# A change to a kernel

A Trainium2 kernel in raw Bass. Each change is traced through the code before it is run; then its result is given, and at the end why.

## The inputs

From the reference program:

~~~python
D_MODEL = 1024
BATCH = 1
SEQ = 1024
DEPTH = 2
RET_HEADS = 4
RET_DK = 128
RET_DV = 256
RET_CHUNK = 128
RET_QK_W = RET_HEADS * RET_DK
RET_V_W = RET_HEADS * RET_DV
DN_HEADS = 8
DN_DK = 128
DN_DV = 128
DN_CHUNK = 64
DN_QK_W = DN_HEADS * DN_DK
DN_V_W = DN_HEADS * DN_DV
CONV_K = 4
CONV_W = 2 * DN_QK_W + DN_V_W
ROPE_BASE = 10000.0
EPS = 1e-6
SPLITS = (RET_QK_W, RET_QK_W, RET_V_W, RET_V_W,
          DN_QK_W, DN_QK_W, DN_V_W, DN_V_W, DN_HEADS, DN_HEADS,
          D_MODEL, D_MODEL)
IN_W = sum(SPLITS)
kernel_name = "hybrid_retention_gated_deltanet_parallel"
_drawn_inputs = setup_inputs
def setup_inputs(seed: int = 0) -> dict:
    key = jax.random.key(seed)
    ks = jax.random.split(key, 12)
    f32 = jnp.float32
    x = jax.random.normal(ks[0], (BATCH, SEQ, D_MODEL), f32)
    norm_gain = 1.0 + 0.02 * jax.random.normal(ks[1], (DEPTH, D_MODEL), f32)
    w_in = jax.random.normal(ks[2], (DEPTH, D_MODEL, IN_W), f32) * D_MODEL ** -0.5
    conv_w = jax.random.normal(ks[3], (DEPTH, CONV_K, CONV_W), f32) * CONV_K ** -0.5
    a_log = jnp.log(jax.random.uniform(ks[4], (DEPTH, DN_HEADS), f32, 1.0, 16.0))
    dt = jnp.exp(jax.random.uniform(ks[5], (DEPTH, DN_HEADS), f32, np.log(1e-3), np.log(1e-1)))
    dt_bias = dt + jnp.log(-jnp.expm1(-dt))
    dn_norm_gain = 1.0 + 0.02 * jax.random.normal(ks[6], (DEPTH, DN_DV), f32)
    w_up_ret = jax.random.normal(ks[7], (DEPTH, RET_V_W, D_MODEL), f32) * RET_V_W ** -0.5
    w_up_dn = jax.random.normal(ks[8], (DEPTH, DN_V_W, D_MODEL), f32) * DN_V_W ** -0.5
    w_out = jax.random.normal(ks[9], (DEPTH, D_MODEL, D_MODEL), f32) * D_MODEL ** -0.5
    final_gain = 1.0 + 0.02 * jax.random.normal(ks[10], (D_MODEL,), f32)
    return {"x": x, "norm_gain": norm_gain, "w_in": w_in, "conv_w": conv_w, "a_log": a_log,
            "dt_bias": dt_bias, "dn_norm_gain": dn_norm_gain, "w_up_ret": w_up_ret,
            "w_up_dn": w_up_dn, "w_out": w_out, "final_gain": final_gain}
def setup_inputs(seed=0):
    import zlib
    import numpy as np
    out = dict(_drawn_inputs(seed))
    spreads = {}
    factors = {'dn_norm_gain': 6.295, 'final_gain': 2.92}
    for name, (base, spread) in spreads.items():
        noise = np.random.default_rng([zlib.crc32(name.encode()), seed]).standard_normal(out[name].shape)
        drawn = base * np.exp(spread * noise) if base else spread * noise
        out[name] = __import__('jax').numpy.asarray(drawn.astype(out[name].dtype))
    for name, factor in factors.items():
        out[name] = (out[name] * factor).astype(out[name].dtype)
    return out
~~~

## The kernel

This version passes the check below. Parts that the changes do not touch are left out, as marked.

~~~python
from contextlib import ExitStack
import numpy as np
import concourse.bass as bass
from concourse import mybir
F32 = mybir.dt.float32
F32R = mybir.dt.float32r
ALU = mybir.AluOpType
ACT = mybir.ActivationFunctionType
P = 128
D_MODEL, SEQ, DEPTH = 1024, 1024, 2
KT = D_MODEL // P
HALF = 512
NHALF = SEQ // HALF
CPH = HALF // P
NCH = SEQ // P
RH, RDV = 4, 256
DH = 8
# ... lines 18 to 23 left out
BA0, GR0, GD0 = 7168, 7184, 8208
# ... lines 25 to 33 stand in the diff
C_ALL = 11 * P
# ... lines 35 to 39 left out
        self.sem, self.per = handle, per
    def after(self, t, k):
        return t * self.per + (self.per + k)
def constants():
# ... lines 44 to 54 left out
    rope = np.stack([np.concatenate([cos, cos]), np.concatenate([-sin, sin])], 1).astype(np.float32)
    ret = np.zeros((RH, P, 2 * P + 2), np.float64)
    for h in range(RH):
        lg = np.log1p(-(2.0 ** (-5 - h)))
        ret[h, :, 0:P] = np.where(col >= row, np.exp(np.maximum(col - row, 0) * lg), 0) * DK ** -0.5
        ret[h, :, P:2 * P] = np.exp((col + 1.0) * lg)
# ... lines 61 to 67 stand in the diff
        if n < len(LEVELS) - 1:
# ... lines 69 to 72 left out
    s += [7, ("o_back",)]
# ... lines 74 to 80 stand in the diff
        else:
# ... lines 82 to 98 left out
    for n, x in enumerate(steps):
        out.append(x)
        if x[0] == "fill":
# ... lines 102 to 110 stand in the diff
                    if i == 4:
# ... lines 112 to 120 left out
def build(nc, x, norm_gain, w_in, conv_w, a_log, dt_bias, dn_gain, w_up_ret, w_up_dn, w_out, final_gain,
          masks, rope, ret, out):
    ctx = ExitStack()
    with ctx:
        def sb(name, shape, dt=F32):
            return ctx.enter_context(nc.sbuf_tensor(name, shape, dt))
        def signal(name, per):
            s = Signal(ctx.enter_context(nc.semaphore(name)), per)
            signals.append(s)
            return s
        def plain(name):
            return ctx.enter_context(nc.semaphore(name))
        signals = []
        act_hi = sb("act_hi", [P, KT, SEQ], F32R)
        act_lo = sb("act_lo", [P, KT, SEQ], F32R)
        o_all = sb("o_all", [P, KT, SEQ])
# ... lines 137 to 144 left out
        dngh = sb("dngh", [P, 1])
        negh = sb("negh", [P, 16])
        arena_at = -(-nc.sbuf_base // 32) * 32
        arena = sb("arena", [P, ARENA])
# ... lines 149 to 162 left out
        def ar(name, shape, dt=F32):
            n = int(np.prod(shape[1:]))
            a = place["at"]
            place["at"] = a + n
            assert place["at"] <= ARENA, (name, place)
            if dt is F32:
                v = arena[:, a:a + n]
                if len(shape) == 3:
                    v = v.rearrange("p (a b) -> p a b", a=shape[1])
                if len(shape) == 4:
                    v = v.rearrange("p (a b c) -> p a b c", a=shape[1], b=shape[2])
                return v
            return nc.alloc_sbuf_tensor_at(name, shape, dt, offset=arena_at + 4 * a)
# ... lines 176 to 180 left out
        sz = ar("sz", [P, SEQ])
# ... lines 182 to 192 left out
        on = ar("on", [P, CPH, P])
# ... lines 194 to 197 left out
        rope_t = ar("rope_t", [P, 2, SEQ])
# ... lines 199 to 213 left out
# ... lines 214 to 221 stand in the diff
        ssq = ar("ssq", [P, SEQ])
# ... lines 223 to 237 left out
        dense_ps = ctx.enter_context(nc.psum_tensor("dense_ps", [P, 2, HALF], F32))
        wk = [ctx.enter_context(nc.psum_tensor(f"work{n}", [P, HALF], F32)) for n in range(6)]
        def chunks(bank):
# ... lines 241 to 247 stand in the diff
# ... lines 248 to 257 left out
        dense_ok = [signal("dense_done0", 1), signal("dense_done1", 1)]
        dense_free = [signal("dense_free0", 1), signal("dense_free1", 1)]
# ... lines 260 to 266 left out
        n_lo = [signal("norm_lo_even", KT // 2), signal("norm_lo_odd", KT // 2)]
# ... lines 268 to 274 left out
        conv_s = signal("conv_steps", 24)
# ... lines 276 to 279 left out
        gt_st = [signal("gate_stored0", 32), signal("gate_stored1", 32)]
# ... lines 281 to 300 left out
# ... lines 301 to 306 stand in the diff
# ... lines 307 to 312 left out
# ... lines 313 to 323 stand in the diff
        xn_ok = signal("x_new", 2)
        xn_st = signal("x_stored", 32)
        def settled(eng):
            eng.sem_inc(waited, 1)
        block = ctx.enter_context(nc.Block())
        def w_src(t, what, col=0):
            return what[t, :, bass.ds(col, P)].rearrange("(k p) n -> p k n", p=P)
        @block.sync
        def _(eng):
# ... lines 333 to 336 left out
            def load_w(g, src, parts=1):
                eng.wait_ge(w_lo_ok.sem, w_lo_ok.after(g, 0))
                settled(eng)
                for a in range(parts):
                    ks = slice(a * KT // parts, (a + 1) * KT // parts)
                    eng.dma_start(w_raw[:, ks, :], src[:, ks, :]).then_inc(w_in_ok.sem, 16)
# ... lines 343 to 348 left out
            with eng.Fori(0, DEPTH) as lay:
# ... lines 350 to 373 left out
                def head_loads(h, last):
# ... lines 375 to 377 left out
                    for hf in range(NHALF):
# ... lines 379 to 391 left out
                        elif not last:
                            for j, c0 in enumerate((DK0, DV0, DQ0)):
                                load_w(m + BLK_HEADS + 3 + j, w_src(l, w_in, c0 + P + h * P))
# ... lines 395 to 402 stand in the diff
                    load_w(m, w_src(l, w_in, RK0 + h * P))
# ... lines 404 to 411 left out
# ... lines 412 to 418 stand in the diff
                    load_w(n + (BLK_OUT + j), w_src(l, w_out, j * P))
                eng.wait_ge(xn_ok.sem, xn_ok.after(l * KT + KT - 1, 2))
                settled(eng)
                for c in range(2):
                    eng.dma_start(x_dram[4 * c:4 * c + 4, :, :].rearrange("k p t -> p k t"),
                                  o_all[:, 4 * c:4 * c + 4, :]).then_inc(xn_st.sem, 16)
# ... lines 425 to 432 left out
        def _(eng):
# ... lines 434 to 437 left out
            def dense_pieces(g, slot, hi, lo, inc=1, ready=None, halves=range(NHALF)):
                for b in halves:
                    seg = slice(b * HALF, (b + 1) * HALF)
                    for k in range(KT):
                        if k == 0:
# ... lines 443 to 450 stand in the diff
                                   start=False, stop=False)
                        mm = eng.matmul(dense_ps[:, b, :], w_lo[:, slot, k, :], hi[:, k, seg],
                                        start=False, stop=(k == KT - 1))
                        if k == KT - 1:
                            mm.then_inc(dense_ok[b].sem, inc)
                        yield
            def dense(*a, **kw):
                for _ in dense_pieces(*a, **kw):
                    pass
# ... lines 460 to 475 left out
            with eng.Fori(0, DEPTH) as lay:
# ... lines 477 to 479 left out
# ... lines 480 to 486 stand in the diff
                    mm = eng.transpose(wk[3][:, 16 * c:16 * c + 16], ba[:, c * P:(c + 1) * P], ident[0:16, 0:16])
# ... lines 488 to 503 left out
                def delta_head(h, last):
# ... lines 505 to 512 stand in the diff
                        fills = stream(hf)
# ... lines 514 to 520 stand in the diff
                                    next(fills)
# ... lines 522 to 607 left out
                        for _ in fills:
                            pass
# ... lines 610 to 622 stand in the diff
                            yield from dense_pieces(m + BLK_RET + j, (BLK_RET + j) % 2, act_hi, act_lo,
                                                    halves=(hf,))
                    for hf in range(NHALF):
# ... lines 626 to 648 left out
                        for c in range(CPH):
# ... lines 650 to 662 left out
# ... lines 663 to 677 stand in the diff
# ... lines 678 to 685 left out
        def _(eng):
# ... lines 687 to 699 left out
            with eng.Fori(0, DEPTH) as lay:
# ... lines 701 to 749 left out
                def delta_head(h, last):
                    t = eng.snap(l * DH + h)
                    m = eng.snap(n + h * 6)
                    def finish_half(hf, i):
                        j, b = i // 2, i % 2
                        g = m + (BLK_HEADS + 3 * hf + j)
                        if hf == 0:
# ... lines 757 to 762 left out
                            else:
# ... lines 764 to 767 left out
                                eng.sem_inc(dense_free[b].sem, 1)
                                eng.dma_start(gate_dram[j - 1, bass.ds(h, 1), :, b * HALF:(b + 1) * HALF]
                                              .rearrange("k p t -> p (k t)"), gate_t[:, b, :])\
                                   .then_inc(gt_st[b].sem, 16)
# ... lines 772 to 778 stand in the diff
                            elif what == "tanh":
                                kqv_tanh(t if hf == 0 else t + 1, step[1] // 2, step[1] % 2)
                            elif what == "tokens":
                                eng.wait_ge(sqr_ok.sem, sqr_ok.after(t, 2 * hf))
                                for a in range(2):
                                    eng.wait_ge(kq_ps.sem, kq_ps.after(t, 2 * hf + a + 1))
                                    eng.activation(sq[:, a, :], wk[3 * a][:, :], ACT.Square).then_inc(sq_ok.sem, 1)
# ... lines 786 to 803 left out
                            elif what == "w":
                                eng.wait_ge(w_ps.sem, w_ps.after(t, hf + 1))
                                eng.activation(nw, chunks(3), ACT.Copy, scale=-1.0).then_inc(nw_ok.sem, 1)
# ... lines 807 to 847 stand in the diff
# ... lines 848 to 852 left out
                    for e in range(2):
# ... lines 854 to 859 stand in the diff
                            eng.sem_inc(dense_free[b].sem, 1)
                    for hf in range(NHALF):
                        eng.wait_ge(rtok_ps.sem, rtok_ps.after(t, 2 * hf + 2))
# ... lines 863 to 880 stand in the diff
                squares(l + 1, KT - 1)
            norm_root(DEPTH)
            for i in range(NCH):
# ... lines 884 to 886 left out
                eng.activation(xin[:, i % 2, 0:HALF], wk[0][:, :], ACT.Copy).then_inc(out_ok, 1)
# ... lines 888 to 891 left out
        def _(eng):
            def split_w(g, slot, inc=1):
                eng.wait_ge(w_in_ok.sem, w_in_ok.after(g, 16 * inc))
                eng.wait_ge(dense_ok[1].sem, dense_ok[1].after(g, -1))
                eng.tensor_copy(w_hi[:, slot, :, :], w_raw[:, :, :]).then_inc(w_hi_ok.sem, inc)
# ... lines 897 to 947 left out
            with eng.Fori(0, DEPTH) as lay:
# ... lines 949 to 1024 left out
                def delta_head(h, last):
# ... lines 1026 to 1030 left out
                    eng.tensor_copy(hs, small[:, :, bass.ds(h, 1), :].rearrange("p a h c -> p a (h c)"))\
# ... lines 1032 to 1038 stand in the diff
                        eng.wait_ge(sz_ok.sem, sz_ok.after(t, b + 1))
                        eng.sem_inc(dense_free[b].sem, 1)
                    for hf in range(NHALF):
# ... lines 1042 to 1048 stand in the diff
                                split_w(m + idx, idx % 2)
# ... lines 1050 to 1139 left out
                                       .then_inc(on_ok.sem, 1)
# ... lines 1141 to 1189 stand in the diff
                            eng.wait_ge(swap_ok.sem, swap_ok.after(t, 2 * i + 2))
                            eng.wait_ge(rpart.sem, rpart.after(t, i))
                            eng.tensor_tensor(rt1, dense_ps[:, b, :], rope_t[:, 0, seg], ALU.mult).then_inc(rrot.sem, 1)
                            eng.tensor_tensor(rt2, swap[:, b, :], rope_t[:, 1, seg], ALU.mult).then_inc(rrot.sem, 1)
                            eng.wait_ge(rrot.sem, rrot.after(t, 2 * i + 2))
                            eng.sem_inc(dense_free[b].sem, 1)
# ... lines 1196 to 1206 left out
                    for hf in range(NHALF):
# ... lines 1208 to 1218 left out
                        for c in range(CPH):
# ... lines 1220 to 1224 left out
                            else:
                                eng.wait_ge(ro_ps.sem, ro_ps.after(t, cc))
                                eng.wait_ge(rst_ok.sem, rst_ok.after(t, cc))
                                eng.scalar_tensor_tensor(out=rstate[:, (cc + 1) % 2, :], in0=rstate[:, cc % 2, :],
                                                         scalar=rcon[:, 2 * P + 1:2 * P + 2], in1=src,
# ... lines 1230 to 1235 stand in the diff
                            eng.bn_stats(bst[:, c, :], o_src).then_inc(rbn.sem, 1)
                        for c in range(CPH):
                            eng.wait_ge(rbn.sem, rbn.after(t, 10 * hf + c + 1))
                            settled(eng)
# ... lines 1240 to 1247 stand in the diff
                            ins = eng.tensor_scalar(ron[:, c, :], o_src, bmv[:, c, 0:1], brs[:, 1, c:c + 1],
# ... lines 1249 to 1261 stand in the diff
                        split_w(n + idx + 1, (idx + 1) % 2)
# ... lines 1263 to 1273 stand in the diff
# ... lines 1274 to 1278 left out
        def _(eng):
            def split_w(g, slot, inc=1):
                eng.wait_ge(w_hi_ok.sem, w_hi_ok.after(g, inc))
                eng.tensor_tensor(w_lo[:, slot, :, :], w_raw[:, :, :], w_hi[:, slot, :, :].bitcast(F32), ALU.subtract)\
                   .then_inc(w_lo_ok.sem, inc)
            eng.memset(negh[:, :], -0.5).then_inc(pool_set, 1)
            eng.wait_ge(pool_set, 1)
            with eng.Fori(0, DEPTH) as lay:
# ... lines 1287 to 1296 left out
                def delta_head(h, last):
                    t = eng.snap(l * DH + h)
                    m = eng.snap(n + h * 6)
                    for hf in range(NHALF):
                        cs = slice(CPH * hf, CPH * hf + CPH)
# ... lines 1302 to 1308 stand in the diff
# ... lines 1309 to 1345 left out
# ... lines 1346 to 1377 stand in the diff
        "final_gain"]
def kernel(**inputs):
# ... lines 1380 to 1385 left out
    for name, a in given.items():
        arrays[f"in_{name}"] = a
        args.append(nc.dram_tensor(f"in_{name}", a.shape, mybir.dt.from_np(a.dtype), kind="ExternalInput").ap())
# ... lines 1389 to 1392 left out
~~~

## The check

Each version is built for the chip and then run in the instruction-level simulator with its race detector on. The run must end, and the outputs must be finite and agree with the reference within bounds. A version can fail by a data race, a semaphore race, a deadlock, NaN or inf, wrong values, a read of memory that it has not written, or a refusal by the build. The simulator fills memory that was never written with NaN and refuses most reads of bytes that still belong to an earlier tile.

## Change 1, to the kernel above

~~~diff
--- before.py
+++ after.py
@@ -25,9 +25,9 @@
 LEVELS = [2, 4, 8, 16, 32, 64]
 HBUF = 4
 BLK_BA, BLK_KVQ0, BLK_HEADS = 0, 2, 5
-BLK_UPD = BLK_HEADS + 6 * DH - 3
-BLK_RET = BLK_UPD + KT
-BLK_UPR = BLK_RET + 6 * RH
+BLK_RET = BLK_HEADS + 6 * DH - 3
+BLK_UPD = BLK_RET + 6 * RH
+BLK_UPR = BLK_UPD + KT
 BLK_OUT = BLK_UPR + KT
 NBLK = BLK_OUT + KT
 C_ID, C_UP, C_NEG, C_M1, C_LV, C_ONE = 0, P, 2 * P, 3 * P, 4 * P, 10 * P
@@ -61,7 +61,7 @@
         ret[h, :, 2 * P] = np.exp((P - 1 - i) * lg) * DK ** -0.5
         ret[h, :, 2 * P + 1] = np.exp(P * lg)
     return {"masks": masks, "rope": rope.reshape(P, 2 * SEQ), "ret": ret.astype(np.float32)}
-def deltanet_schedule(hf, fills):
+def deltanet_schedule(hf, fills, tail=False):
     s = [("tokens",), 7, ("khat_back",), 2, ("grams",), 3, ("x_first",), 1]
     for n in range(len(LEVELS)):
         s += [("inv_y", n), 1, ("inv_xt", n), 1]
@@ -74,7 +74,7 @@
     steps, left = [], fills
     for x in s:
         if isinstance(x, int):
-            x = min(x, left)
+            x = min(x, 1 if tail else left, left)
             left -= x
             if x:
                 steps.append(("fill", x))
@@ -102,9 +102,11 @@
             if ("o_back",) in steps[n + 1:n + 3]:
                 spread(6)
             for i in range(pieces // KT, (pieces + x[1]) // KT):
-                out.append(("evac", i))
                 if i % 2 == 0:
                     waiting.insert(0, ("split", i // 2))
+                if tail:
+                    continue
+                out.append(("evac", i))
                 if hf == 0 and i < 2:
                     waiting.append(("z_silu", i))
                 if hf == 1 and i < 5:
@@ -214,8 +216,8 @@
         plan()
         o_hi = ar("o_hi", [P, KT, SEQ], F32R)
         o_lo = ar("o_lo", [P, KT, SEQ], F32R)
+        stage = ar("stage", [P, 4, HALF])
         gy = ar("gy", [P, 2, HALF])
-        y1 = ar("y1", [P, 2, HALF])
         yf = ar("yf", [P, 2, HALF])
         plan()
         nsq = ar("nsq", [P, 2, SEQ])
@@ -241,7 +243,7 @@
             return wk[bank][:, :].rearrange("p (c t) -> p c t", c=CPH)
         x_dram = nc.dram_tensor("x_scratch", [KT, P, SEQ], F32)
         gate_dram = nc.dram_tensor("gate_scratch", [2, KT, P, SEQ], F32)
-        y_dram = nc.dram_tensor("y_scratch", [KT, P, SEQ], F32)
+        o_dram = nc.dram_tensor("o_scratch", [DH, P, SEQ], F32)
         row_dram = nc.dram_tensor("row_scratch", [2, DH, SEQ], F32)
         const_in = plain("const_in")
         waited = plain("waited")
@@ -301,6 +303,7 @@
         osq_ok, og_s, og_p, on_ok = signal("o_squares", 2), signal("o_norm_steps", 8), signal("o_power", 2), signal("o_normed", 2)
         ob_ps, ob_ok = signal("o_back_psum", 2), signal("o_ready", 2)
         rgl = signal("o_scale", 2)
+        o_st = [signal("o_stored0", 16), signal("o_stored1", 16)]
         rope_in = signal("rope_loaded", 16)
         rc_in = signal("ret_consts_loaded", 16)
         swap_ok = signal("swap_ready", 8)
@@ -313,11 +316,11 @@
         ro_ps, rbn = signal("ret_o_psum", 8), signal("ret_stats", 20)
         rpw, ron_ok = signal("ret_rstd", 2), signal("ret_o_normed", 2)
         rob_ps, rob_ok = signal("ret_o_back_psum", 4), signal("ret_o_ready", 4)
-        oh_ok = signal("o_hi_ready", KT)
-        ol_ok = [signal("o_lo_even", KT // 2), signal("o_lo_odd", KT // 2)]
+        od_in = [signal(f"o_d_loaded{i}", 64) for i in range(4)]
+        od_hi = signal("o_d_hi", 2 * KT)
+        od_lo_p, od_lo_v = signal("o_d_lo_pool", KT + KT // 2), signal("o_d_lo_vector", KT // 2)
+        oh_ok, ol_ok = signal("o_hi_ready", KT), signal("o_lo_ready", KT)
         g_in = [signal("gate_loaded0", 16), signal("gate_loaded1", 16)]
-        y_in = [signal("y_loaded0", 16), signal("y_loaded1", 16)]
-        y_st = [signal("y_stored0", 16), signal("y_stored1", 16)]
         yg_ok, yf_ok = signal("y_gated", 2), signal("y_merged", 2)
         yh_ok, yl_ok = signal("y_hi", 2), signal("y_lo", 2)
         xo_in = [signal("x_loaded0", 16), signal("x_loaded1", 16)]
@@ -395,8 +398,6 @@
                 with eng.Fori(0, DH - 1) as h:
                     head_loads(h, False)
                 head_loads(DH - 1, True)
-                for j in range(KT):
-                    load_w(n + (BLK_UPD + j), w_src(l, w_up_dn, j * P))
                 with eng.Fori(0, RH) as h:
                     t = eng.snap(l * RH + h)
                     m = eng.snap(n + h * 6 + BLK_RET)
@@ -412,7 +413,11 @@
                     settled(eng)
                     eng.wait_ge(rqd_ok.sem, rqd_ok.after(t, 0))
                     settled(eng)
+                    eng.wait_ge(ob_ok.sem, ob_ok.after(l * DH + DH - 1, 2))
+                    settled(eng)
                     eng.dma_start(rcon, ret[bass.ds(h, 1), :, :].rearrange("h p n -> p (h n)")).then_inc(rc_in.sem, 16)
+                for j in range(KT):
+                    load_w(n + (BLK_UPD + j), w_src(l, w_up_dn, j * P))
                 for j in range(KT):
                     load_w(n + (BLK_UPR + j), w_src(l, w_up_ret, j * P))
                 for j in range(KT):
@@ -443,8 +448,9 @@
                             if b == halves[0]:
                                 eng.wait_ge(w_lo_ok.sem, w_lo_ok.after(g, 1))
                             eng.wait_ge(dense_free[b].sem, dense_free[b].after(g, 0))
-                        if ready is not None and b == 0:
-                            eng.wait_ge(*ready(k))
+                        w = ready(b, k) if ready is not None else None
+                        if w is not None:
+                            eng.wait_ge(*w)
                         eng.matmul(dense_ps[:, b, :], w_hi[:, slot, k, :], hi[:, k, seg],
                                    start=(k == 0), stop=False)
                         eng.matmul(dense_ps[:, b, :], w_hi[:, slot, k, :], lo[:, k, seg],
@@ -480,7 +486,7 @@
                 settled(eng)
                 eng.transpose(wk[2][:, 0:ROWS], prow, ident[0:ROWS, 0:ROWS]).then_inc(cols_ps, 1)
                 norm_sums(l)
-                dense(n + BLK_BA, 0, act_hi, act_lo, 2, lambda k: (n_lo[k % 2].sem, n_lo[k % 2].after(l, k // 2 + 1)))
+                dense(n + BLK_BA, 0, act_hi, act_lo, 2, lambda b, k: None if b else (n_lo[k % 2].sem, n_lo[k % 2].after(l, k // 2 + 1)))
                 eng.wait_ge(b_row.sem, b_row.after(l, 2))
                 settled(eng)
                 for c in range(NCH):
@@ -505,8 +511,7 @@
                     t = eng.snap(l * DH + h)
                     m = eng.snap(n + h * 6)
                     def stream(hf):
-                        js = range(3) if hf == 0 else range(0 if last else 3)
-                        for j in js:
+                        for j in range(1 if last and hf else 3):
                             jj = 3 * hf + j
                             yield from dense_pieces(m + BLK_HEADS + jj, (BLK_HEADS + jj) % 2, act_hi, act_lo)
                     for hf in range(NHALF):
@@ -514,7 +519,7 @@
                         seg = slice(hf * HALF, (hf + 1) * HALF)
                         def ch(ap, c):
                             return ap[:, hf * HALF + c * P:hf * HALF + (c + 1) * P]
-                        for step in deltanet_schedule(hf, 16 * (3 if hf == 0 or not last else 0)):
+                        for step in deltanet_schedule(hf, 16 * (1 if last and hf else 3), last and hf == 1):
                             what = step[0]
                             if what == "fill":
                                 for _ in range(step[1]):
@@ -610,13 +615,16 @@
                 with eng.Fori(0, DH - 1) as h:
                     delta_head(h, False)
                 delta_head(DH - 1, True)
-                for j in range(KT):
-                    dense(n + BLK_UPD + j, (BLK_UPD + j) % 2, o_hi, o_lo,
-                          ready=(lambda k: (ol_ok[k % 2].sem, ol_ok[k % 2].after(l * 2, k // 2 + 1))) if j == 0 else None)
-                with eng.Fori(0, RH) as h:
+                def od_ready(b, k):
+                    if b == 0:
+                        return od_lo_p.sem, od_lo_p.after(l, k + 1)
+                    if k % 2 == 0:
+                        return od_lo_p.sem, od_lo_p.after(l, KT + k // 2 + 1)
+                    return od_lo_v.sem, od_lo_v.after(l, k // 2 + 1)
+                def ret_head(h, last):
                     t = eng.snap(l * RH + h)
                     m = eng.snap(n + h * 6)
-                    for j in range(4):
+                    for j in range(1, 4):
                         dense(m + BLK_RET + j, (BLK_RET + j) % 2, act_hi, act_lo)
                     def z_stream(hf):
                         for j in (4, 5):
@@ -663,15 +671,27 @@
                             fill(1 if c < CPH - 1 else 8)
                         for _ in fills:
                             pass
+                        if hf == 1:
+                            following = dense_pieces(m + BLK_RET + 6, (BLK_RET + 6) % 2, act_hi, act_lo,
+                                                     ready=od_ready if last else None)
+                            for _ in range(KT):
+                                next(following)
                         eng.wait_ge(ron_ok.sem, ron_ok.after(t, hf + 1))
                         for e in range(2):
                             turn(2 + e, [ron[:, c, e * P:(e + 1) * P] for c in range(CPH)]).then_inc(rob_ps.sem, 1)
+                    for _ in following:
+                        pass
+                with eng.Fori(0, RH - 1) as h:
+                    ret_head(h, False)
+                ret_head(RH - 1, True)
+                for j in range(1, KT):
+                    dense(n + BLK_UPD + j, (BLK_UPD + j) % 2, act_hi, act_lo)
                 for j in range(KT):
                     dense(n + BLK_UPR + j, (BLK_UPR + j) % 2, o_hi, o_lo,
-                          ready=(lambda k: (ol_ok[k % 2].sem, ol_ok[k % 2].after(l * 2 + 1, k // 2 + 1))) if j == 0 else None)
+                          ready=(lambda b, k: None if b else (ol_ok.sem, ol_ok.after(l, k + 1))) if j == 0 else None)
                 for j in range(KT):
                     dense(n + BLK_OUT + j, (BLK_OUT + j) % 2, act_hi, act_lo,
-                          ready=(lambda k: (yl_ok.sem, yl_ok.after(l * KT + k, 2))) if j == 0 else None)
+                          ready=(lambda b, k: None if b else (yl_ok.sem, yl_ok.after(l * KT + k, 2))) if j == 0 else None)
             norm_sums(DEPTH)
             for i in range(NCH):
                 if i % CPH == 0:
@@ -772,7 +792,10 @@
                         else:
                             raw_evac(g, t + 1, 2 * j, b, (0, 1, 0)[j])
                     for hf in range(NHALF):
-                        for step in deltanet_schedule(hf, 16 * (3 if hf == 0 or not last else 0)):
+                        if last and hf == 1:
+                            eng.wait_ge(conv_s.sem, conv_s.after(t, 24))
+                            eng.dma_start(rope_t, rope.rearrange("p (a t) -> p a t", a=2)).then_inc(rope_in.sem, 16)
+                        for step in deltanet_schedule(hf, 16 * (1 if last and hf else 3), last and hf == 1):
                             what = step[0]
                             if what == "evac":
                                 finish_half(hf, step[1])
@@ -807,41 +830,38 @@
                             elif what == "state_out" and step[1] == CPH - 1:
                                 eng.wait_ge(o_ps.sem, o_ps.after(t, CPH * hf + CPH))
                                 eng.activation(xx, chunks(1), ACT.Square).then_inc(osq_ok.sem, 1)
+                        eng.wait_ge(ob_ok.sem, ob_ok.after(t, hf + 1))
+                        seg = slice(hf * HALF, (hf + 1) * HALF)
+                        eng.dma_start(o_dram[bass.ds(h, 1), :, seg].rearrange("k p t -> p (k t)"), sz[:, seg])\
+                           .then_inc(o_st[hf].sem, 16)
                 with eng.Fori(0, DH - 1) as h:
                     delta_head(h, False)
                 delta_head(DH - 1, True)
-                def merge_streams(a):
-                    if a == 0:
-                        for b in range(NHALF):
-                            eng.wait_ge(gt_st[b].sem, gt_st[b].after(l * DH + DH - 1, 32))
-                        eng.wait_ge(ob_ok.sem, ob_ok.after(l * DH + DH - 1, 2))
-                    else:
-                        for b in range(NHALF):
-                            eng.wait_ge(y_st[b].sem, y_st[b].after(l * KT + KT - 1, 16))
-                        eng.wait_ge(rob_ok.sem, rob_ok.after(l * RH + RH - 1, 4))
-                    for k in range(KT):
-                        eng.activation(o_hi[:, k, :], o_all[:, k, :], ACT.Copy).then_inc(oh_ok.sem, 1)
-                    for j in range(KT):
-                        g = l * (2 * KT) + (a * KT + j)
-                        for b in range(NHALF):
-                            seg = slice(b * HALF, (b + 1) * HALF)
-                            eng.wait_ge(yg_ok.sem, yg_ok.after(g, b - 1))
-                            eng.dma_start(gy[:, b, :], gate_dram[a, j, :, seg]).then_inc(g_in[b].sem, 16)
-                            if a:
-                                eng.wait_ge(yf_ok.sem, yf_ok.after(l * KT + j, b - 1))
-                                eng.dma_start(y1[:, b, :], y_dram[j, :, seg]).then_inc(y_in[b].sem, 16)
-                        if a == 0:
-                            for b in range(NHALF):
-                                eng.wait_ge(yg_ok.sem, yg_ok.after(g, b + 1))
-                                eng.dma_start(y_dram[j, :, b * HALF:(b + 1) * HALF], y1[:, b, :])\
-                                   .then_inc(y_st[b].sem, 16)
-                merge_streams(0)
-                for b in range(NHALF):
-                    eng.wait_ge(y_st[b].sem, y_st[b].after(l * KT + KT - 1, 16))
-                eng.dma_start(rope_t, rope.rearrange("p (a t) -> p a t", a=2)).then_inc(rope_in.sem, 16)
-                with eng.Fori(0, RH) as h:
+                def o_d_load(i):
+                    b, k = i // KT, i % KT
+                    if i >= KT + 4 and k % 2:
+                        eng.wait_ge(od_lo_v.sem, od_lo_v.after(l, (k - 4) // 2 + 1))
+                    elif i >= KT + 4:
+                        eng.wait_ge(od_lo_p.sem, od_lo_p.after(l, KT + (k - 4) // 2 + 1))
+                    elif i >= 4:
+                        eng.wait_ge(od_lo_p.sem, od_lo_p.after(l, i - 3))
+                    eng.dma_start(stage[:, i % 4, :], o_dram[k, :, b * HALF:(b + 1) * HALF]).then_inc(od_in[i % 4].sem, 16)
+                def o_d_hi(i):
+                    b, k = i // KT, i % KT
+                    eng.wait_ge(od_in[i % 4].sem, od_in[i % 4].after(l, 16 * (i // 4 + 1)))
+                    eng.wait_ge(dense_ok[b].sem, dense_ok[b].after(n + BLK_UPD - 1, 1))
+                    eng.activation(act_hi[:, k, b * HALF:(b + 1) * HALF], stage[:, i % 4, :], ACT.Copy)\
+                       .then_inc(od_hi.sem, 1)
+                    if i + 4 < 2 * KT:
+                        o_d_load(i + 4)
+                def ret_head(h, last):
                     t = eng.snap(l * RH + h)
                     m = eng.snap(n + h * 6)
+                    if last:
+                        for b in range(NHALF):
+                            eng.wait_ge(o_st[b].sem, o_st[b].after(l * DH + DH - 1, 16))
+                        for i in range(4):
+                            o_d_load(i)
                     for j in range(2):
                         for b in range(NHALF):
                             eng.wait_ge(dense_ok[b].sem, dense_ok[b].after(m + BLK_RET + j, 1))
@@ -854,6 +874,7 @@
                         for b in range(NHALF):
                             eng.wait_ge(dense_ok[b].sem, dense_ok[b].after(m + BLK_RET + 2 + e, 1))
                             eng.wait_ge(rtok_ps.sem, rtok_ps.after(t, 0))
+                            eng.wait_ge(o_st[1].sem, o_st[1].after(l * DH + DH - 1, 16))
                             eng.activation(rvT[:, e, b * HALF:(b + 1) * HALF], dense_ps[:, b, :], ACT.Copy)\
                                .then_inc(rv_ok.sem, 1)
                             eng.wait_ge(rv_ok.sem, rv_ok.after(t, 2 * e + b + 1))
@@ -863,18 +884,44 @@
                         eng.wait_ge(ro_ps.sem, ro_ps.after(t, CPH * hf))
                         for e in range(2):
                             eng.activation(rvt[:, :, e * P:(e + 1) * P], chunks(2 + e), ACT.Copy).then_inc(rvt_ok.sem, 1)
+                        if last and hf == 1:
+                            for i in range(KT // 2):
+                                o_d_hi(i)
                         for e in range(2):
                             eng.wait_ge(dense_ok[hf].sem, dense_ok[hf].after(m + BLK_RET + 4 + e, 1))
                             eng.wait_ge(rsz_ok.sem, rsz_ok.after(t, 2 * hf + e - 1))
                             eng.activation(rth[:, e, :], dense_ps[:, hf, :], ACT.Tanh, scale=0.5).then_inc(rth_ok.sem, 1)
-                merge_streams(1)
-                eng.wait_ge(yf_ok.sem, yf_ok.after(l * KT + KT - 1, 2))
+                            if last and hf == 1 and e == 0:
+                                for i in range(KT // 2, KT):
+                                    o_d_hi(i)
+                with eng.Fori(0, RH - 1) as h:
+                    ret_head(h, False)
+                ret_head(RH - 1, True)
+                def gate_load(a, j, b):
+                    eng.wait_ge(yg_ok.sem, yg_ok.after(l * (2 * KT) + (a * KT + j), b - 1))
+                    eng.dma_start(gy[:, b, :], gate_dram[a, j, :, b * HALF:(b + 1) * HALF]).then_inc(g_in[b].sem, 16)
+                for b in range(NHALF):
+                    eng.wait_ge(gt_st[b].sem, gt_st[b].after(l * DH + DH - 1, 32))
+                    gate_load(0, 0, b)
+                for i in range(KT, 2 * KT):
+                    o_d_hi(i)
+                eng.wait_ge(rob_ok.sem, rob_ok.after(l * RH + RH - 1, 4))
+                for k in range(KT):
+                    eng.activation(o_hi[:, k, :], o_all[:, k, :], ACT.Copy).then_inc(oh_ok.sem, 1)
+                for j in range(1, KT):
+                    for b in range(NHALF):
+                        gate_load(0, j, b)
+                for j in range(KT):
+                    for b in range(NHALF):
+                        gate_load(1, j, b)
+                eng.wait_ge(od_lo_v.sem, od_lo_v.after(l, KT // 2))
+                eng.wait_ge(od_lo_p.sem, od_lo_p.after(l, KT + KT // 2))
                 eng.wait_ge(x0_stored, 16)
                 eng.wait_ge(xn_st.sem, xn_st.after(l, 0))
                 for j in range(KT):
                     for b in range(NHALF):
                         eng.wait_ge(xn_ok.sem, xn_ok.after(l * KT + j, b - 1))
-                        eng.dma_start(y1[:, b, :], x_dram[j, :, b * HALF:(b + 1) * HALF]).then_inc(xo_in[b].sem, 16)
+                        eng.dma_start(stage[:, b, :], x_dram[j, :, b * HALF:(b + 1) * HALF]).then_inc(xo_in[b].sem, 16)
                     if j:
                         squares(l + 1, j - 1)
                 eng.wait_ge(xn_ok.sem, xn_ok.after(l * KT + KT - 1, 2))
@@ -1032,7 +1079,7 @@
                        .then_inc(hs_ok.sem, 1)
                     def z_silu(b):
                         eng.wait_ge(th_ok.sem, th_ok.after(t, 6 + b + 1))
-                        eng.wait_ge(ob_ok.sem, ob_ok.after(t, 0))
+                        eng.wait_ge(o_st[b].sem, o_st[b].after(t, 0))
                         eng.scalar_tensor_tensor(out=sz[:, b * HALF:(b + 1) * HALF], in0=th[:, b, :], scalar=1.0,
                                                  in1=dense_ps[:, b, :], op0=ALU.add, op1=ALU.mult)\
                            .then_inc(sz_ok.sem, 1)
@@ -1042,7 +1089,7 @@
                         cs = slice(CPH * hf, CPH * hf + CPH)
                         def per_token(ap):
                             return ap.unsqueeze(2).to_broadcast([P, CPH, P])
-                        for step in deltanet_schedule(hf, 16 * (3 if hf == 0 or not last else 0)):
+                        for step in deltanet_schedule(hf, 16 * (1 if last and hf else 3), last and hf == 1):
                             what = step[0]
                             if what == "split":
                                 idx = BLK_HEADS + 3 * hf + step[1] + 1
@@ -1141,49 +1188,18 @@
                             elif what == "o_back":
                                 eng.wait_ge(ob_ps.sem, ob_ps.after(t, hf + 1))
                                 eng.scalar_tensor_tensor(
-                                    out=o_all[:, bass.ds(h, 1), hf * HALF:(hf + 1) * HALF].rearrange("p k t -> p (k t)"),
-                                    in0=wk[1][:, :], scalar=dngh[:, 0:1], in1=sz[:, hf * HALF:(hf + 1) * HALF],
+                                    out=sz[:, hf * HALF:(hf + 1) * HALF], in0=wk[1][:, :], scalar=dngh[:, 0:1], in1=sz[:, hf * HALF:(hf + 1) * HALF],
                                     op0=ALU.mult, op1=ALU.mult).then_inc(ob_ok.sem, 1)
                 with eng.Fori(0, DH - 1) as h:
                     delta_head(h, False)
                 delta_head(DH - 1, True)
-                def merge(a):
-                    for k in range(1, KT, 2):
-                        eng.wait_ge(oh_ok.sem, oh_ok.after(l * 2 + a, k + 1))
-                        eng.tensor_tensor(o_lo[:, k, :], o_all[:, k, :], o_hi[:, k, :].bitcast(F32), ALU.subtract)\
-                           .then_inc(ol_ok[1].sem, 1)
-                    for j in range(KT):
-                        idx = (BLK_UPR if a else BLK_UPD) + j
-                        split_w(n + idx + 1, (idx + 1) % 2)
-                        g = l * (2 * KT) + (a * KT + j)
-                        for b in range(NHALF):
-                            eng.wait_ge(dense_ok[b].sem, dense_ok[b].after(n + idx, 1))
-                            eng.wait_ge(g_in[b].sem, g_in[b].after(g, 16))
-                            if a == 0:
-                                eng.wait_ge(y_st[b].sem, y_st[b].after(l * KT + j, 0))
-                                eng.scalar_tensor_tensor(out=y1[:, b, :], in0=gy[:, b, :], scalar=1.0,
-                                                         in1=dense_ps[:, b, :], op0=ALU.add, op1=ALU.mult)\
-                                   .then_inc(yg_ok.sem, 1)
-                                eng.wait_ge(yg_ok.sem, yg_ok.after(g, b + 1))
-                                eng.sem_inc(dense_free[b].sem, 1)
-                            else:
-                                eng.wait_ge(yl_ok.sem, yl_ok.after(l * KT + j, b - 1))
-                                eng.scalar_tensor_tensor(out=yf[:, b, :], in0=gy[:, b, :], scalar=1.0,
-                                                         in1=dense_ps[:, b, :], op0=ALU.add, op1=ALU.mult)\
-                                   .then_inc(yg_ok.sem, 1)
-                                eng.wait_ge(yg_ok.sem, yg_ok.after(g, b + 1))
-                                eng.sem_inc(dense_free[b].sem, 1)
-                                eng.wait_ge(y_in[b].sem, y_in[b].after(l * KT + j, 16))
-                                eng.tensor_tensor(yf[:, b, :], yf[:, b, :], y1[:, b, :], ALU.add).then_inc(yf_ok.sem, 1)
-                                eng.wait_ge(yf_ok.sem, yf_ok.after(l * KT + j, b + 1))
-                                eng.tensor_copy(act_hi[:, j, b * HALF:(b + 1) * HALF], yf[:, b, :]).then_inc(yh_ok.sem, 1)
-                merge(0)
-                with eng.Fori(0, RH) as h:
+                def ret_head(h, last):
                     t = eng.snap(l * RH + h)
                     m = eng.snap(n + h * 6)
                     eng.wait_ge(rope_in.sem, rope_in.after(l, 16))
                     for j in range(2):
-                        split_w(m + BLK_RET + j + 1, (BLK_RET + j + 1) % 2)
+                        if j:
+                            split_w(m + BLK_RET + 2, (BLK_RET + 2) % 2)
                         for b in range(NHALF):
                             i = 2 * j + b
                             seg = slice(b * HALF, (b + 1) * HALF)
@@ -1230,6 +1246,8 @@
                                                          op0=ALU.mult, op1=ALU.add).then_inc(rst_ok.sem, 1)
                             if c == CPH - 2:
                                 z_silu(hf, 0)
+                        if hf == 1:
+                            split_w(m + BLK_RET + 6, (BLK_RET + 6) % 2)
                         for c in range(CPH):
                             o_src = wk[4 if c < 2 else 1][:, (c % 2) * RDV:(c % 2 + 1) * RDV]
                             eng.wait_ge(ro_ps.sem, ro_ps.after(t, CPH * hf + 2 * (c // 2) + 2))
@@ -1240,8 +1258,6 @@
                             eng.bn_aggr(bmv[:, c, :], bst[:, c, :]).then_inc(rbn.sem, 1)
                         eng.wait_ge(rbn.sem, rbn.after(t, 10 * hf + 8))
                         eng.tensor_scalar(brs[:, 0, :], bmv[:, :, 1], EPS, None, ALU.add).then_inc(rbn.sem, 2)
-                        if hf == 1:
-                            split_w(m + BLK_RET + 6, (BLK_RET + 6) % 2)
                         eng.wait_ge(rpw.sem, rpw.after(t, hf + 1))
                         for c in range(CPH):
                             o_src = wk[4 if c < 2 else 1][:, (c % 2) * RDV:(c % 2 + 1) * RDV]
@@ -1249,13 +1265,47 @@
                                                     ALU.subtract, ALU.mult)
                         ins.then_inc(ron_ok.sem, 1)
                         z_silu(hf, 1)
+                        if hf == 1:
+                            split_w(m + BLK_RET + 7, (BLK_RET + 7) % 2)
                         for e in range(2):
                             eng.wait_ge(rob_ps.sem, rob_ps.after(t, 2 * hf + e + 1))
                             eng.scalar_tensor_tensor(
                                 out=o_all[:, bass.ds(h * 2 + e, 1), seg].rearrange("p k t -> p (k t)"),
                                 in0=wk[2 + e][:, :], scalar=0.5, in1=rsz[:, e, seg],
                                 op0=ALU.mult, op1=ALU.mult).then_inc(rob_ok.sem, 1)
-                merge(1)
+                with eng.Fori(0, RH - 1) as h:
+                    ret_head(h, False)
+                ret_head(RH - 1, True)
+                for k in range(1, KT, 2):
+                    eng.wait_ge(od_hi.sem, od_hi.after(l, KT + k + 1))
+                    eng.tensor_tensor(act_lo[:, k, HALF:SEQ], stage[:, k % 4, :], act_hi[:, k, HALF:SEQ].bitcast(F32),
+                                      ALU.subtract).then_inc(od_lo_v.sem, 1)
+                def gated(a, j, b, dst):
+                    g = l * (2 * KT) + (a * KT + j)
+                    eng.wait_ge(dense_ok[b].sem, dense_ok[b].after(n + (BLK_UPR if a else BLK_UPD) + j, 1))
+                    eng.wait_ge(g_in[b].sem, g_in[b].after(g, 16))
+                    eng.scalar_tensor_tensor(out=dst, in0=gy[:, b, :], scalar=1.0, in1=dense_ps[:, b, :],
+                                             op0=ALU.add, op1=ALU.mult).then_inc(yg_ok.sem, 1)
+                    eng.wait_ge(yg_ok.sem, yg_ok.after(g, b + 1))
+                    eng.sem_inc(dense_free[b].sem, 1)
+                for j in range(KT):
+                    if j:
+                        split_w(n + BLK_UPD + j + 1, (BLK_UPD + j + 1) % 2)
+                    eng.wait_ge(oh_ok.sem, oh_ok.after(l, j + 1))
+                    eng.tensor_tensor(o_lo[:, j, :], o_all[:, j, :], o_hi[:, j, :].bitcast(F32), ALU.subtract)\
+                       .then_inc(ol_ok.sem, 1)
+                    eng.wait_ge(ol_ok.sem, ol_ok.after(l, j + 1))
+                    for b in range(NHALF):
+                        gated(0, j, b, o_all[:, j, b * HALF:(b + 1) * HALF])
+                for j in range(KT):
+                    split_w(n + BLK_UPR + j + 1, (BLK_UPR + j + 1) % 2)
+                    for b in range(NHALF):
+                        seg = slice(b * HALF, (b + 1) * HALF)
+                        eng.wait_ge(yl_ok.sem, yl_ok.after(l * KT + j, b - 1))
+                        gated(1, j, b, yf[:, b, :])
+                        eng.tensor_tensor(yf[:, b, :], yf[:, b, :], o_all[:, j, seg], ALU.add).then_inc(yf_ok.sem, 1)
+                        eng.wait_ge(yf_ok.sem, yf_ok.after(l * KT + j, b + 1))
+                        eng.tensor_copy(act_hi[:, j, seg], yf[:, b, :]).then_inc(yh_ok.sem, 1)
                 for j in range(KT):
                     idx = BLK_OUT + j
                     if j < KT - 1:
@@ -1263,11 +1313,8 @@
                     for b in range(NHALF):
                         eng.wait_ge(dense_ok[b].sem, dense_ok[b].after(n + idx, 1))
                         eng.wait_ge(xo_in[b].sem, xo_in[b].after(l * KT + j, 16))
-                        if j == 0:
-                            for lo in ol_ok:
-                                eng.wait_ge(lo.sem, lo.after(l * 2 + 1, KT // 2))
                         eng.scalar_tensor_tensor(out=o_all[:, j, b * HALF:(b + 1) * HALF], in0=dense_ps[:, b, :],
-                                                 scalar=0.5, in1=y1[:, b, :], op0=ALU.mult, op1=ALU.add)\
+                                                 scalar=0.5, in1=stage[:, b, :], op0=ALU.mult, op1=ALU.add)\
                            .then_inc(xn_ok.sem, 1)
                         eng.wait_ge(xn_ok.sem, xn_ok.after(l * KT + j, b + 1))
                         eng.sem_inc(dense_free[b].sem, 1)
@@ -1302,7 +1349,7 @@
                         def per_token(ap):
                             return ap.unsqueeze(2).to_broadcast([P, CPH, P])
                         gcb3 = gcb.rearrange("p (c t) -> p c t", c=CPH)
-                        for step in deltanet_schedule(hf, 16 * (3 if hf == 0 or not last else 0)):
+                        for step in deltanet_schedule(hf, 16 * (1 if last and hf else 3), last and hf == 1):
                             what = step[0]
                             if what == "split":
                                 idx = BLK_HEADS + 3 * hf + step[1] + 1
@@ -1346,32 +1393,40 @@
                 with eng.Fori(0, DH - 1) as h:
                     delta_head(h, False)
                 delta_head(DH - 1, True)
-                def merge(a):
-                    for k in range(0, KT, 2):
-                        eng.wait_ge(oh_ok.sem, oh_ok.after(l * 2 + a, k + 1))
-                        eng.tensor_tensor(o_lo[:, k, :], o_all[:, k, :], o_hi[:, k, :].bitcast(F32), ALU.subtract)\
-                           .then_inc(ol_ok[0].sem, 1)
-                    for j in range(KT):
-                        idx = (BLK_UPR if a else BLK_UPD) + j
-                        split_w(n + idx + 1, (idx + 1) % 2)
-                        if a:
-                            for b in range(NHALF):
-                                seg = slice(b * HALF, (b + 1) * HALF)
-                                eng.wait_ge(yh_ok.sem, yh_ok.after(l * KT + j, b + 1))
-                                eng.tensor_tensor(act_lo[:, j, seg], yf[:, b, :], act_hi[:, j, seg].bitcast(F32),
-                                                  ALU.subtract).then_inc(yl_ok.sem, 1)
-                merge(0)
-                with eng.Fori(0, RH) as h:
+                def ret_head(h, last):
                     t = eng.snap(l * RH + h)
                     m = eng.snap(n + h * 6)
-                    for j in range(5):
+                    for j in range(1, 5):
                         split_w(m + BLK_RET + j + 1, (BLK_RET + j + 1) % 2)
                     for hf in range(NHALF):
+                        if last and hf == 1:
+                            for k in range(KT):
+                                eng.wait_ge(od_hi.sem, od_hi.after(l, k + 1))
+                                eng.tensor_tensor(act_lo[:, k, 0:HALF], stage[:, k % 4, :],
+                                                  act_hi[:, k, 0:HALF].bitcast(F32), ALU.subtract).then_inc(od_lo_p.sem, 1)
+                                if k == KT // 2 + 1:
+                                    split_w(m + BLK_RET + 6, (BLK_RET + 6) % 2)
+                        elif hf == 1:
+                            split_w(m + BLK_RET + 6, (BLK_RET + 6) % 2)
                         eng.wait_ge(rbn.sem, rbn.after(t, 10 * hf + 10))
                         eng.tensor_tensor(brs[:, 1, :], brs[:, 0, :], negh[:, 0:CPH], ALU.pow).then_inc(rpw.sem, 1)
-                        if hf == 1:
-                            split_w(m + BLK_RET + 6, (BLK_RET + 6) % 2)
-                merge(1)
+                    split_w(m + BLK_RET + 7, (BLK_RET + 7) % 2)
+                with eng.Fori(0, RH - 1) as h:
+                    ret_head(h, False)
+                ret_head(RH - 1, True)
+                for k in range(0, KT, 2):
+                    eng.wait_ge(od_hi.sem, od_hi.after(l, KT + k + 1))
+                    eng.tensor_tensor(act_lo[:, k, HALF:SEQ], stage[:, k % 4, :], act_hi[:, k, HALF:SEQ].bitcast(F32),
+                                      ALU.subtract).then_inc(od_lo_p.sem, 1)
+                for j in range(1, KT):
+                    split_w(n + BLK_UPD + j + 1, (BLK_UPD + j + 1) % 2)
+                for j in range(KT):
+                    split_w(n + BLK_UPR + j + 1, (BLK_UPR + j + 1) % 2)
+                    for b in range(NHALF):
+                        seg = slice(b * HALF, (b + 1) * HALF)
+                        eng.wait_ge(yh_ok.sem, yh_ok.after(l * KT + j, b + 1))
+                        eng.tensor_tensor(act_lo[:, j, seg], yf[:, b, :], act_hi[:, j, seg].bitcast(F32),
+                                          ALU.subtract).then_inc(yl_ok.sem, 1)
                 for j in range(KT - 1):
                     split_w(n + BLK_OUT + j + 1, (BLK_OUT + j + 1) % 2)
 _INS = ["x", "norm_gain", "w_in", "conv_w", "a_log", "dt_bias", "dn_norm_gain", "w_up_ret", "w_up_dn", "w_out",
~~~

### Trace

1. Diff inventory.
- Block order becomes RET, UPD, UPR.
- `deltanet_schedule` gains `tail`.
- The merge arena gains `stage` [P,4,512] and loses `y1`.
- `y_dram` becomes `o_dram`.
- New semaphores: `o_st`, `od_in`, `od_hi`, `od_lo_p`, `od_lo_v`. `oh_ok` and `ol_ok` now count 8 per layer.
- Sync: UPD loads move after RET, and `rcon` gains an `ob_ok` wait.
- PE: `ready(b,k)`, RET block 0 inside the last delta head, and `following`.
- Act: `rope_t` load moves early, `o_dram` stores, `o_d_load`/`o_d_hi`, gates prefetched.
- DVE: `o_back` writes `sz`, splits move, UPD output goes to `o_all`.
- Pool: low halves of the reloaded delta outputs go to `act_lo`.

2. Block numbers. BLK_RET = 5+48-3 = 50, UPD = 50+24 = 74, UPR = 82, OUT = 90, NBLK = 98. The last delta head (h=7) streams `m + BLK_HEADS + 3` = n+42+8 = n+50, which is RET+0. The last ret head's `m + BLK_RET + 6` = n+18+56 = n+74, which is UPD+0. RET stays even, so slot parities hold, and 98 is even. The sync order of loads is RET, UPD, UPR, OUT, the same order. This closes.

3. Are blocks split exactly once? In the tail, i=0 gives `split` 0, with idx = BLK_HEADS+4, so n+42+9 = n+51 = RET+1. RET+0 is split by hf 0, j=2. In a ret head, DVE's j=1 splits RET+2, with the middle ones in unprinted lines; Pool does `range(1, 5)`, giving RET+2 to RET+5. Both then split RET+6 and RET+7. For the last head these are UPD+0 and UPD+1, and the UPD loops start at j=1 with UPD+2. UPR j=7 splits OUT+0. No block is skipped or doubled on the printed lines.

4. Does the tail schedule issue 16 pieces? Each integer yields at most 1. The list holds at least 4 integers plus 2 per level for 6 levels, plus more, and PE has `for _ in fills: pass`. The split enters after 8 pieces. RET+0 is not evacuated in the tail; its evacuation is in `ret_head` j=0, and no later dense piece is streamed until then. Closes, with the lines that place leftovers left out.

5. Semaphore base. `after(t,k)` = t*per+per+k, so every signal is read as primed by `per`. `dense_ok[1].after(g,-1)` then means block g-2 done, the previous user of the slot. Counts per layer: each `od_in` slot gets 4 loads at 16 = 64; `od_hi` 16; `od_lo_p` 8+4 = 12; `od_lo_v` 4; `o_st` one DMA of 16 per head per half; `rope_in` one DMA. All agree.

6. `sz` as output and store source. DVE writes `sz` in `o_back`, Act waits `ob_ok.after(t, hf+1)` and stores it. The next head's `z_silu` waits `o_st[b].after(t, 0)`, meaning the prior head's store landed. At t=0 this is primed. Could Act's new wait block DVE? `o_back` needs `ob_ps` from PE, and the evacuations listed for that half stand before Act's wait. No cycle.

7. Last ret head, hf=1, as a queue walk. Act copies `rvt`, then runs `o_d_hi(0..3)`. These need `dense_ok[0]` of UPD-1, which finished in hf 0. `o_d_load(4)` waits `od_lo_p` 1; Pool does k=0 after `od_hi` 1. Then Act does tanh for e=0. Block 4, half 1 is a z piece and `rsz_ok` needs count 1 of hf 0.
DVE does `z_silu(1,0)`, then splits UPD; it needs block 4 half 1 done, which it is. Pool reaches k=5 and splits UPD low. Act's `o_d_hi(4..7)` loads 8 to 11 and waits `od_lo_p` 5 to 8; Pool k=6,7 follow the split. Act's tanh e=1 comes after. Pool then waits `rbn` 20, which DVE reaches without that tanh. No cycle.

8. PE `following`: eight `next` calls are half 0, k=0..7. Needs: `w_lo_ok` for UPD, `dense_free[0]` from hf 0, and `od_lo_p` k+1, all available. PE then waits `ron_ok` and turns. Half 1 waits `dense_free[1]` from `z_silu(1,1)`, and for k=0 `od_lo_p` 9, for k=1 `od_lo_v` 1. Pool reaches that after splitting UPD+1; DVE's split of it precedes its `rob_ps` wait, and PE has already issued those turns. Closes.

9. Stage slots. Load 12 waits `od_lo_p` KT+1 (lo of i=8). Load 13 waits `od_lo_v` 1 (lo of i=9, k=1). Load 15 has k=7, waits `od_lo_v` 2 (k=3). Each guards its own slot. `act_hi` half b is overwritten only after block UPD-1 half b; `act_lo` follows through `od_hi`. The x loads into `stage` wait for the final low counts of both engines.

10. Merge. DVE makes `o_lo[j]`, waits `ol_ok`, and only then `gated(0,j,b)` overwrites `o_all[j]`; Act's read is closed by `oh_ok` j+1. `gate_load` waits `yg_ok.after(g, b-1)`, the previous gy user of that half. In UPR, `yf` waits `yl_ok` b-1; the add follows `yg_ok`; `yf_ok` precedes the copy. DVE overwrites `act_hi[:, j]` after `dense_ok` of UPR+j, so all UPD reads are done.

11. Removed waits. `yf_ok` before the x loads guarded `y1`; its replacement is on `stage`. `squares(l+1,0)` could write early into the next arena plan, but Act first waits `xn_ok` for block OUT+0, after all UPR matmuls. The removed `ol_ok` wait at OUT covered Pool reads of `o_all`; DVE now does those reads itself and waits. Closes.

12. Early arena reuse. Act's final `ob_ok` wait puts delta work behind ret writes; PE's RET+1 waits `dense_free`, given by DVE past `o_back`. `rcon` waits `ob_ok`. `rvT` waits only `o_st[1]`: is `sz[:, 0:512]`, read by the `o_st[0]` DMA, covered by a ret buffer? The Trainium skill page on DMA says completion is not FIFO per issuing engine. The offsets are left out, so no overlap is shown. Likewise `stage` starts at float 16384, `gy` at 18432; both are filled during or near the last ret head, and stay safe if ret's plan ends below 16384. The placements are left out.

13. Space: the merge plan grows from 19456 to 20480 floats, 4 KiB, against an unprinted ARENA; its assert cannot be evaluated. The operand types match the former `o_hi`/`o_lo` operations, all SBUF for Pool.

14. Weighing. Every printed count, slot and queue order closes. The riskiest new accesses are the early `stage` and `gy` fills and `rvT` over the `sz` store. `o_st[1]` closes the shown part, and the remaining doubt is hidden layout only. The forecast is a pass, with a data race as the main alternative.

Verdict before the run: it passes the check (chance of passing: 75 in 100).

### Result

The version passed the check. It also gave the right result on a Trainium2 chip.

## Why change 1 passed

A near version failed with a data race:

~~~text
RaceCondition: Single-core race (core 0)
WRITE(arena) without proper synchronization with prior op READ(arena) that updates o_stored1 to 144, but this WRITE only waited on o_stored1 >= 128. The prior op is SDMA packets on HWDGE queue of Activation (qActDynamicHW) engines 0,1,2,3,4,5,6,7,8,9,10,11,12,13,14,15 (#48 on engine 0).
Prior Instruction I-5805 : ACT DMACopy wait:S[o_ready]>=R[Activation_tmp_5747] out=[dt.float32@o_scratch_set+918016:[[1024, 128], [1, 512]]] in=[dt.float32@arena_set+7688:[[21056, 128], [1, 512]]] queue=qActDynamicHW mode=Copy oob_is_err=True cce_op=AluOpType.bypass single_packet=False ant_dge_precooked=True  update:S[o_stored1]+=16
[cut]
~~~

From that version to this one:

~~~diff
--- before.py
+++ after.py
@@ -875,4 +875,5 @@
                             eng.wait_ge(dense_ok[b].sem, dense_ok[b].after(m + BLK_RET + 2 + e, 1))
                             eng.wait_ge(rtok_ps.sem, rtok_ps.after(t, 0))
+                            eng.wait_ge(o_st[1].sem, o_st[1].after(l * DH + DH - 1, 16))
                             eng.activation(rvT[:, e, b * HALF:(b + 1) * HALF], dense_ps[:, b, :], ACT.Copy)\
                                .then_inc(rv_ok.sem, 1)
~~~

The fragile place is `sz`. `o_back` now writes the delta output into it and Act's DMA stores it to `o_dram`, while retention buffers reuse the same arena. `ob_ok` shows only that DVE wrote `sz`, not that the DMA has read it. The rule comes from the DMA skill page: only the full completion count of the semaphore shows that a transfer is done. In this version Act waits `o_st[1].after(l * DH + DH - 1, 16)` before each `rvT` write.

The near version lacks just that line. For layer 0, head 7, the value is 7*16+16+16 = 144. The message reports a write that had waited only for 128, which equals `o_st[b].after(t, 0)` in `z_silu` at t=7. It covers the stores of heads 0 to 6, not the last. The store I-5805 reads 512 floats at arena offset 7688, the `sz[:, seg]` source of the store that updates `o_stored1`. The message does not print the writer; it is likely the `rvT` activation, since that wait is the only difference. The later `o_st` waits stand only under `if last:`, too late for the first retention heads. The offset of `rvT` is not printed. The simulator pass and the correct chip run are separate results.

The trace in hindsight. The forecast was right. Step 12 decided it: it set `rvT` against the `sz` store and named the `o_st[1]` wait. Step 12 left the layout open and rested on left-out offsets, as did the `stage` and `gy` placement; step 4 rested on hidden leftover placement. The message gives an arena row of 21056 floats, so step 13's 20480 fits with 576 spare. It also places the second half of `sz` at 7688, hence the first half at 7176. The pass settles for the simulator that the `o_st[0]` store meets no unordered write, and that the early `stage` and `gy` loads are ordered.

To carry over. When a buffer that an engine only computed with becomes a DMA source in shared memory, check that the next phase's first overlapping write waits for the last store's full completion count, since a wait one head older is not enough.
